# Loading the memory gain g_mem into its column layout at the start of the projection stage

A Trainium2 kernel in raw Bass, reviewed for correctness before it was run.

## The reference

~~~python
import math
import jax, jax.numpy as jnp
from jax import lax
import numpy as np
D_MODEL = 1024
BATCH = 1
SEQ = 2048
DEPTH = 1
DEC_BATCH = 8
DEC_SEQ = 8
PAST_LEN = 16384
PAGE_SIZE = 128
N_MEM = 256
MIX_WIDTH = 2 * D_MODEL
ML_WIDTH = D_MODEL
ML_HEADS = 4
ML_HEAD_DIM = ML_WIDTH // ML_HEADS
CONV_CH = D_MODEL // 2
CONV_K = 3
XA_WIDTH = D_MODEL // 2
XA_HEADS = 4
XA_HEAD_DIM = XA_WIDTH // XA_HEADS
CHUNK = 64
EPS = 1e-6
IN_SIZES = [ML_WIDTH] * 5 + [ML_HEADS, ML_HEADS] + [CONV_CH] * 4 + [XA_WIDTH] * 2
IN_COLS = sum(IN_SIZES)
kernel_name = "hybrid_mlstm_shortconv_memxattn_step"
def rms_norm(x, g):
    xf = x.astype(jnp.float32)
    r = lax.rsqrt(jnp.mean(xf * xf, axis=-1, keepdims=True) + EPS)
    return (xf * r).astype(x.dtype) * g
def split_in(p):
    idx = [int(c) for c in np.cumsum(IN_SIZES)[:-1]]
    return jnp.split(p, idx, axis=-1)
def mlstm_chunkwise(q, k, v, i_pre, logf, C0, n0, m0):
    out_dtype = q.dtype
    f32 = jnp.float32
    B, T, H, d = q.shape
    L = math.gcd(T, CHUNK)
    nc = T // L
    def to_chunks(a):
        a = a.astype(f32).reshape((B, nc, L) + a.shape[2:])
        return jnp.moveaxis(a, 1, 0)
    xs = tuple(to_chunks(a) for a in (q, k, v, i_pre, logf))
    causal = jnp.tril(jnp.ones((L, L), dtype=bool))
    def step(carry, inp):
        C, n, m = carry
        qb, kb, vb, ib, fb = inp
        F = jnp.moveaxis(jnp.cumsum(fb, axis=1), 1, 2)
        ig = jnp.moveaxis(ib, 1, 2)
        Dm = ig[:, :, None, :] + F[:, :, :, None] - F[:, :, None, :]
        Dm = jnp.where(causal, Dm, -jnp.inf)
        inter = m[:, :, None] + F
        m_t = jnp.maximum(inter, jnp.max(Dm, axis=-1))
        S = jnp.einsum('bthd,bshd->bhts', qb, kb) * jnp.exp(Dm - m_t[..., None])
        w_inter = jnp.exp(inter - m_t)
        num = (w_inter[..., None] * jnp.einsum('bthd,bhde->bhte', qb, C)
               + jnp.einsum('bhts,bshe->bhte', S, vb))
        den = w_inter * jnp.einsum('bthd,bhd->bht', qb, n) + jnp.sum(S, axis=-1)
        h = num / jnp.maximum(jnp.abs(den), jnp.exp(-m_t))[..., None]
        m_new = m_t[:, :, -1]
        F_L = F[:, :, -1]
        w_C = jnp.exp(m + F_L - m_new)
        w_s = jnp.exp(ig + F_L[..., None] - F - m_new[..., None])
        C_new = w_C[..., None, None] * C + jnp.einsum('bhs,bshd,bshe->bhde', w_s, kb, vb)
        n_new = w_C[..., None] * n + jnp.einsum('bhs,bshd->bhd', w_s, kb)
        return (C_new, n_new, m_new), jnp.moveaxis(h, 1, 2)
    (C, n, m), hs = lax.scan(step, (C0.astype(f32), n0.astype(f32), m0.astype(f32)), xs)
    h = jnp.moveaxis(hs, 0, 1).reshape(B, T, H, d)
    return (h.astype(out_dtype), C.astype(out_dtype), n.astype(out_dtype), m.astype(out_dtype))
def memory_kv(mem, g_mem, w_mem_kv):
    B = mem.shape[0]
    kv = rms_norm(mem, g_mem) @ w_mem_kv
    mk, mv = jnp.split(kv, 2, axis=-1)
    return (mk.reshape(B, N_MEM, XA_HEADS, XA_HEAD_DIM), mv.reshape(B, N_MEM, XA_HEADS, XA_HEAD_DIM))
def hybrid_layer(x, mem_k, mem_v, C0, n0, m0, conv0,
                 g_norm, w_in, b_if, g_head, conv_w, conv_b, w_out):
    B, T, _ = x.shape
    xn = rms_norm(x, g_norm)
    proj = xn @ w_in
    (q, k, v, o_pre, z_ml, i_pre, f_pre,
     b_g, c_g, xc, z_cv, q_x, z_x) = split_in(proj)
    heads = lambda a: a.reshape(B, T, ML_HEADS, ML_HEAD_DIM)
    i_pre = i_pre + b_if[:ML_HEADS]
    logf = jax.nn.log_sigmoid(f_pre + b_if[ML_HEADS:])
    h, C, n, m = mlstm_chunkwise(heads(q), heads(k) * (ML_HEAD_DIM ** -0.5), heads(v),
                                 i_pre, logf, C0, n0, m0)
    h = jax.nn.sigmoid(heads(o_pre)) * h
    h = rms_norm(h, g_head.reshape(ML_HEADS, ML_HEAD_DIM))
    y_ml = h.reshape(B, T, ML_WIDTH) * jax.nn.silu(z_ml)
    u = c_g * xc
    ext = jnp.concatenate([conv0.astype(u.dtype), u], axis=1)
    yc = conv_b + sum(conv_w[j] * ext[:, j:j + T] for j in range(CONV_K))
    y_cv = b_g * yc * jax.nn.silu(z_cv)
    conv_new = ext[:, T:]
    qx = q_x.reshape(B, T, XA_HEADS, XA_HEAD_DIM)
    s = jnp.einsum('bthd,bshd->bhts', qx, mem_k).astype(jnp.float32) * (XA_HEAD_DIM ** -0.5)
    p = jax.nn.softmax(s, axis=-1).astype(x.dtype)
    y_xa = jnp.einsum('bhts,bshd->bthd', p, mem_v).reshape(B, T, XA_WIDTH) * jax.nn.silu(z_x)
    y = jnp.concatenate([y_ml, y_cv, y_xa], axis=-1) @ w_out
    return (x + y, C, n, m, conv_new)
def setup_inputs(seed: int = 0) -> dict:
    key = jax.random.key(seed)
    ks = jax.random.split(key, 20)
    nrm = jax.random.normal
    f32 = jnp.float32
    x_prompt = nrm(ks[0], (BATCH, SEQ, D_MODEL), f32)
    x_sample = nrm(ks[1], (DEC_BATCH, DEC_SEQ, D_MODEL), f32)
    state_mlstm_C = 0.05 * nrm(ks[2], (DEPTH, DEC_BATCH, ML_HEADS, ML_HEAD_DIM, ML_HEAD_DIM), f32)
    state_mlstm_n = 0.5 * nrm(ks[3], (DEPTH, DEC_BATCH, ML_HEADS, ML_HEAD_DIM), f32)
    state_mlstm_m = jax.random.uniform(ks[4], (DEPTH, DEC_BATCH, ML_HEADS), f32, 0.0, 4.0)
    state_conv = 0.5 * nrm(ks[5], (DEPTH, DEC_BATCH, CONV_K - 1, CONV_CH), f32)
    cache_mem_k = nrm(ks[6], (DEPTH, DEC_BATCH, N_MEM, XA_HEADS, XA_HEAD_DIM), f32)
    cache_mem_v = nrm(ks[7], (DEPTH, DEC_BATCH, N_MEM, XA_HEADS, XA_HEAD_DIM), f32)
    mem_prompt = nrm(ks[8], (BATCH, N_MEM, D_MODEL), f32)
    g_norm = 1.0 + 0.05 * nrm(ks[9], (DEPTH, D_MODEL), f32)
    w_in = nrm(ks[10], (DEPTH, D_MODEL, IN_COLS), f32) * D_MODEL ** -0.5
    forget_bias = jnp.tile(jnp.linspace(3.0, 6.0, ML_HEADS, dtype=f32), (DEPTH, 1))
    b_if = jnp.concatenate([0.1 * nrm(ks[11], (DEPTH, ML_HEADS), f32),
                            forget_bias + 0.1 * nrm(ks[12], (DEPTH, ML_HEADS), f32)], axis=-1)
    g_head = 1.0 + 0.05 * nrm(ks[13], (DEPTH, ML_WIDTH), f32)
    conv_w = nrm(ks[14], (DEPTH, CONV_K, CONV_CH), f32) * CONV_K ** -0.5
    conv_b = 0.02 * nrm(ks[15], (DEPTH, CONV_CH), f32)
    g_mem = 1.0 + 0.05 * nrm(ks[16], (DEPTH, D_MODEL), f32)
    w_mem_kv = nrm(ks[17], (DEPTH, D_MODEL, 2 * XA_WIDTH), f32) * D_MODEL ** -0.5
    w_out = nrm(ks[18], (DEPTH, MIX_WIDTH, D_MODEL), f32) * MIX_WIDTH ** -0.5
    g_final = 1.0 + 0.05 * nrm(ks[19], (D_MODEL,), f32)
    return {"x_prompt": x_prompt, "x_sample": x_sample,
            "state_mlstm_C": state_mlstm_C, "state_mlstm_n": state_mlstm_n,
            "state_mlstm_m": state_mlstm_m, "state_conv": state_conv,
            "cache_mem_k": cache_mem_k, "cache_mem_v": cache_mem_v,
            "mem_prompt": mem_prompt,
            "g_norm": g_norm, "w_in": w_in, "b_if": b_if, "g_head": g_head,
            "conv_w": conv_w, "conv_b": conv_b, "g_mem": g_mem, "w_mem_kv": w_mem_kv,
            "w_out": w_out, "g_final": g_final}
def reference(x_prompt, x_sample, state_mlstm_C, state_mlstm_n, state_mlstm_m, state_conv,
              cache_mem_k, cache_mem_v, mem_prompt,
              g_norm, w_in, b_if, g_head, conv_w, conv_b, g_mem, w_mem_kv, w_out, g_final):
    Bp = x_prompt.shape[0]
    dt = x_prompt.dtype
    hp, hs = x_prompt, x_sample
    Cp_l, np_l, mp_l, cvp_l, mkp_l, mvp_l = [], [], [], [], [], []
    Cs_l, ns_l, ms_l, cvs_l = [], [], [], []
    for l in range(DEPTH):
        lw = (g_norm[l], w_in[l], b_if[l], g_head[l], conv_w[l], conv_b[l], w_out[l])
        mk_p, mv_p = memory_kv(mem_prompt, g_mem[l], w_mem_kv[l])
        C0 = jnp.zeros((Bp, ML_HEADS, ML_HEAD_DIM, ML_HEAD_DIM), dt)
        n0 = jnp.zeros((Bp, ML_HEADS, ML_HEAD_DIM), dt)
        m0 = jnp.zeros((Bp, ML_HEADS), dt)
        cv0 = jnp.zeros((Bp, CONV_K - 1, CONV_CH), dt)
        hp, Cp, np_, mp, cvp = hybrid_layer(hp, mk_p, mv_p, C0, n0, m0, cv0, *lw)
        hs, Cs, ns, ms, cvs = hybrid_layer(hs, cache_mem_k[l], cache_mem_v[l],
                                           state_mlstm_C[l], state_mlstm_n[l],
                                           state_mlstm_m[l], state_conv[l], *lw)
        Cp_l.append(Cp); np_l.append(np_); mp_l.append(mp); cvp_l.append(cvp)
        mkp_l.append(mk_p); mvp_l.append(mv_p)
        Cs_l.append(Cs); ns_l.append(ns); ms_l.append(ms); cvs_l.append(cvs)
    y_prompt = rms_norm(hp, g_final)
    y_sample = rms_norm(hs, g_final)
    return (y_prompt, y_sample,
            jnp.stack(Cp_l), jnp.stack(np_l), jnp.stack(mp_l), jnp.stack(cvp_l),
            jnp.stack(mkp_l), jnp.stack(mvp_l),
            jnp.stack(Cs_l), jnp.stack(ns_l), jnp.stack(ms_l), jnp.stack(cvs_l))
_drawn_inputs = setup_inputs
def setup_inputs(seed=0):
    import zlib
    import numpy as np
    out = dict(_drawn_inputs(seed))
    spreads = {}
    factors = {'g_head': 2.912, 'conv_b': 8.0, 'cache_mem_k': 3.737, 'cache_mem_v': 2.917}
    for name, (base, spread) in spreads.items():
        noise = np.random.default_rng([zlib.crc32(name.encode()), seed]).standard_normal(out[name].shape)
        drawn = base * np.exp(spread * noise) if base else spread * noise
        out[name] = __import__('jax').numpy.asarray(drawn.astype(out[name].dtype))
    for name, factor in factors.items():
        out[name] = (out[name] * factor).astype(out[name].dtype)
    return out
~~~

## The kernel before

This version passed the check below.

Parts that the change does not touch are left out, as marked.

~~~python
from contextlib import ExitStack
import concourse.bass as bass
from concourse import mybir
F32 = mybir.dt.float32
F32R = mybir.dt.float32r
ALU = mybir.AluOpType
ACT = mybir.ActivationFunctionType
AX = mybir.AxisListType
P = 128
D = 1024
KD = D // P
T = 2048
DB, DT = 8, 8
TS = DB * DT
TT = T + TS
NT = T // P
H = 4
HD = 256
XD = 128
CC = 512
NM = 256
EPS = 1e-6
MASKED = -1e30
XA_SCALE = XD ** -0.5
K_SCALE = HD ** -0.5
COL_QK, COL_TM, COL_IF, COL_CV = 0, 2048, 5120, 5128
COL_XA = COL_CV + 4 * CC
KM = 8
SQ = 32
WORK_PARTS = [(0, 1024), (1024, 1536), (1536, 2048)]
class Semaphores:
    def __init__(self, nc, stage):
        self.nc, self.made, self.stage = nc, {}, stage
    def __getitem__(self, name):
        if name not in self.made:
            self.made[name] = self.nc.alloc_semaphore(f"{name}_{self.stage}")
# ... lines 37 to 41 left out
def layer(nc, x_prompt, x_sample, st_C, st_n, st_m, st_conv, mem_k, mem_v, mem_prompt,
          g_norm, w_in, b_if, g_head, conv_w, conv_b, g_mem, w_mem_kv, w_out, g_final,
          y_prompt, y_sample, C_prompt, n_prompt, m_prompt, conv_prompt, mk_prompt, mv_prompt,
          C_sample, n_sample, m_sample, conv_sample):
    ctx = ExitStack()
    with ctx:
        S, X, M = (Semaphores(nc, stage) for stage in ("proj", "attend", "recur"))
        ctx.enter_context(nc.allow_non_contiguous_dma(reason="small states and gates change their layout"))
        def dram(name, shape):
            return nc.dram_tensor(name, shape, F32, kind="Internal").ap()
        def sb(c, name, shape, dt=F32, side="left"):
            return c.enter_context(nc.sbuf_tensor(name, shape, dt, side=side))
# ... lines 54 to 61 left out
        bank = [ctx.enter_context(nc.psum_tensor(f"bank{i}", [P, 512], F32)) for i in range(8)]
        ident = sb(ctx, "ident", [P, P])
        columns = gate_columns(lambda *a: sb(ctx, *a))
        def overlay(at, name, shape, dt=F32):
# ... lines 66 to 69 left out
        last_y = overlay(0, "last_y", [P, 2, KM, P], F32R)
        raw = sb(ctx, "raw", [P, KD, 512])
        work = sb(ctx, "work", [P, 2112])
        xf = overlay(0, "xf", [P, 7, 4, HALF])
# ... lines 74 to 78 left out
        with ExitStack() as c01:
# ... lines 80 to 87 left out
            with ExitStack() as c:
                project(nc, block, S, X, lambda *a: sb(c, *a), bank, ident, w, xf, convw, wstage, xh, xl, rows, gm, junk, raw, work, yh, yl,
                        columns, x_prompt, x_sample, g_norm, mem_prompt, g_mem, w_mem_kv, mk_prompt, mv_prompt, w_in, w_out, b_if,
                        g_head, conv_w, conv_b, st_conv, st_m, conv_prompt, conv_sample, m_prompt, m_sample)
        area = sb(ctx, "area", [P, AREA])
# ... lines 93 to 98 left out
        res = overlay(46080, "x_res", [P, 2, D])
        attend(nc, block, S, X, overlay, bank, w, ident, raw, work, convw, area, nT, mask, smask, kv, late_w, res, yh, yl, wmh, wml,
               work[:, 2104:2112], mem_k, mem_v, mv_prompt, w_out, x_prompt, x_sample, st_n)
        recur(nc, block, X, M, overlay, bank, w, ident, raw, last_y, work, wide, syhl, area, nT, mask, smask, columns, late_w, res, yh, yl,
              wmh, wml, g_final, st_C, C_prompt, n_prompt, C_sample, n_sample, y_prompt, y_sample)
def gate_columns(sb):
# ... lines 105 to 114 left out
HALF = 352
PASS = 2 * HALF
PASSES = TT // PASS
ROW_TILES = [[(PASS * s + max(0, P * i - 64 * (s == 1)), 64 if i == (5, 0, 5)[s] else P) for i in range(6)]
             for s in range(PASSES)]
PRODUCTS = ("A11 B11", "S1 T1", "S2 T2", "A12 B21", "S3 T3", "S4 B22", "A22 T4")
A11, S1, S2, A12, S3, S4, A22 = range(7)
HOME = {(0, 0): A11, (0, 1): A12, (1, 0): S3, (1, 1): A22}
# ... lines 123 to 134 left out
NR = 8
SLOTS = 7
WARM = 24
WARM_BETWEEN = 6
ORDER = [("v", 0), ("gate", 0), ("v", 1), ("u", 0), ("qk", 0), ("cv", 0), ("qk", 1), ("u", 1), ("qk", 2), ("cv", 1),
# ... lines 140 to 142 left out
PAIRS = [job for job in ORDER if job[0] != "gate"]
UNITS_A_PASS = len(ORDER)
JOBS = [(s, kind, i) for s in range(PASSES) for kind, i in ORDER]
FIRST_COLUMN = {"qk": COL_QK, "v": COL_TM, "o": COL_TM + D, "z": COL_TM + 2 * D, "qx": COL_XA, "zx": COL_XA + 512}
LOADS, SQUARES, NORMS, BACKS, SUMS = 3, 4, 5, 6, 27
EVERY = 4
def raw_pairs(raw):
    return raw.ap().rearrange("p k n -> p (k n)").rearrange("p (r k n) -> p r k n", r=2, k=KD)
def pair_weights(w_in, kind, i):
    rows = w_in[0].rearrange("(k p) n -> p k n", p=P)
# ... lines 153 to 158 left out
class Chain:
    def __init__(self, eng, sem, base=0):
        self.eng, self.sem, self.base, self.n = eng, sem, base, 0
    def step(self, instruction):
        instruction.then_inc(self.sem, 1)
        self.n += 1
    def sync(self):
        wait(self.eng, self.sem, self.base + self.n)
class Counts:
    def __init__(self):
        blocks = pairs = convs = 0
        last = [0] * 7
        loads, stores = [0, 0], [[0, 0], [0, 0]]
        posts = [0, 0]
        self.block, self.pair, self.free, self.loaded, self.stored, self.posted, self.convs = [], [], [], [], [], [], []
        for s, kind, i in JOBS:
            n = 0 if kind == "gate" else 7
            self.convs.append(convs)
            convs += kind == "u"
            self.block.append(blocks)
            self.free.append(list(last))
            for b in range(n):
                last[b] = blocks + b + 1
            blocks += n
            p = pairs % 2
            self.pair.append(pairs)
            if kind == "gate":
                self.loaded.append(None)
                self.stored.append(None)
                self.posted.append(tuple(posts))
                continue
            loads[p] += 16 * len(pair_weights_count(kind))
            self.loaded.append(loads[p])
            self.stored.append([list(x) for x in stores][p])
            for n in stored_rows(kind):
                stores[p][n] += 16 * store_parts(s, kind, i)
            self.posted.append(tuple(posts))
            if kind in ("z", "zx"):
                posts[0] += 2
            elif kind in ("u", "cv"):
                posts[0] += 1
            pairs += 1
        self.stores = stores
        self.posts = posts[0]
def pair_weights_count(kind):
    return (0, 1) if kind in ("u", "cv") else (0,)
def store_parts(s, kind, i):
    if kind == "qk":
        return 1 if i < 4 else 5
    return (4 + (s == PASSES - 1)) if kind in ("v", "o") else 1
def stored_rows(kind):
    return {"u": (), "cv": (0,), "gate": ()}.get(kind, (0, 1))
COUNTS = Counts()
def project(nc, block, S, X, sb, bank, ident, w, xf, convw, wstage, xh, xl, rows, gmem, junk, raw, work, yh, yl, columns, x_prompt, x_sample,
            g_norm, mem_prompt, g_mem, w_mem_kv, mk_prompt, mv_prompt, w_in, w_out, b_if,
            g_head, conv_w, conv_b, st_conv, st_m, conv_prompt, conv_sample, m_prompt, m_sample):
    wch, wcl = convw[:, 0], convw[:, 1]
    gcol = gmem[:, 0:KD]
    wraw = raw_pairs(raw)
    wt = sb("wt", [P, 3, 4, P])
    wh, wl = sb("wh", [P, 7, 4, P], F32R), sb("wl", [P, 7, 4, P], F32R)
    snap = sb("snap", [P, 4, HALF])
    stage = sb("stage", [P, 2, 2, PASS])
    xin = sb("xin2", [P, D])
    gx = sb("gx2", [P, D])
    wkv = (*(stage[:, 0].rearrange("p a n -> p (a n)")[:, 0:D], stage[:, 1].rearrange("p a n -> p (a n)")[:, 0:D]),
           snap.ap().rearrange("p a n -> p (a n)")[:, 0:D])
    memT = work[:, 0:KD * NM].rearrange("p (k s) -> p k s", k=KD)
    kvs = work[:, 0:2048].rearrange("p (i n) -> p i n", i=4)
    mkT = xin[:, :].rearrange("p (h s) -> p h s", h=H)
    ss1, sd1, rs1 = (sb(n, [P, NR]) for n in ("ss1", "sd1", "rs1"))
    eps = sb("eps", [P, 1])
    ss = sb("ss2", [P, 6, 2])
    ms = sb("ms2", [P, 6])
    rs = sb("rs2", [P, 6])
    mhalf = sb("mhalf", [P, 1])
    gall = sb("gall", [P, 15, 8])
    graw, gd = gall[:, 0:KD], gall[:, KD:12]
    gate_weights = gall.ap().rearrange("p k n -> p (k n)")
    small = sb("small", [P, 88])
    cw = small[:, 8:20].rearrange("p (a j) -> p a j", a=3)
    cb = small[:, 20:24]
    cst = small[:, 24:88].rearrange("p (b w j) -> p b w j", b=DB, w=2)
    keep = sb("keep", [P, 4, 2])
    cnew = sb("cnew", [P, 1 + DB, 2, 4])
    us = sb("us", [P, DB, 10])
    bif = sb("bif", [P, 1])
    R96 = H * NT + H * DB
    gi, gf, gF, gt, gz, gw = (sb(n, [R96, P]) for n in ("gi", "gf", "gF", "gt", "gz", "gw"))
    gi2, gf2 = gF, gw
    gm = sb("gm1", [R96, 1])
    fl, gl, mn, mprev = (sb(n, [H, NT]) for n in ("fl", "gl", "mn", "mprev"))
    ut = work[:, 0:PASS + 2]
    yc = work[:, PASS + 2:2 * PASS + 2]
    th = (work[:, 0:PASS], work[:, PASS + 2:2 * PASS + 2])
    thc = sb("thc", [P, PASS])
    crow = thc[0:72, 0:P]
    srow = gt[0:88, :]
    gst = work[:, 0:HALF]
    N = len(JOBS)
    G = 2 * UNITS_A_PASS + 1
    CN = COUNTS
    LAST_U = JOBS.index((PASSES - 1, "u", 3))
    mkT0, q0, yc0 = (work[:, a:b].rearrange("p (h t) -> p h t", h=4) for a, b in WORK_PARTS)
    pr0 = wstage[:, :].rearrange("p (h t) -> p h t", h=H)
    mx0, nb0, sums0, rsum0 = (work[:, 2048 + H * i:2048 + H * (i + 1)] for i in range(4))
    def row_count(u):
        return P if u < 2 else ROW_TILES[0][u - 2][1]
    def moved(u):
        return sum(1 if x < 2 else len(pieces(0, x - 2)) for x in range(u + 1))
    def backs(u, kh):
        src = bank[2 * (u % 2) + kh].ap().rearrange("p (k n) -> p k n", k=4)
        if u < 2:
            return [(memT[:, 4 * kh:4 * kh + 4, u * P:(u + 1) * P], src)]
        return [(xf[:, HOME[half, kh], :, to:to + n], src[:, :, at:at + n]) for half, to, n, at in pieces(0, u - 2)]
    def place(q):
        return q % UNITS_A_PASS
# ... lines 276 to 318 left out
    def _(sp):
# ... lines 320 to 339 left out
        sp.dma_start(wraw[:, 0, :, :], pair_weights(w_in, *PAIRS[0])[0][1]).then_inc(S["raw_loaded0"], 16)
        for k in range(3, KD):
            load_kv(k)
        sp.dma_start(graw[:, :, :], w_in[0, :, COL_IF:COL_IF + 8].rearrange("(k p) n -> p k n", p=P)).then_inc(S["graw_loaded"], 16)
# ... lines 344 to 488 left out
    def _(pool):
        pool.memset(eps[:, :], EPS).then_inc(S["eps_ready"], 1)
        pool.memset(ident[:, :], 0.0).then_inc(S["ident_zero"], 1)
        pool.wait_ge(S["ident_zero"], 1)
        pool.affine_select(out=ident[:, :], in_=ident[:, :], compare_op=ALU.not_equal, fill=1.0, base=0,
                           pattern=[[-1, P]], channel_multiplier=1).then_inc(S["ident_ready"], 1)
        pool.memset(mhalf[:, :], -0.5).then_inc(S["pool_set"], 1)
# ... lines 496 to 559 left out
    def _(pe):
# ... lines 561 to 564 left out
            for k in range(4):
                pe.matmul(out, wh[:, b, k, :], xh[:, b, k, :], start=(first and k == 0), stop=False, skip_group_check=True)
                pe.matmul(out, wh[:, b, k, :], xl[:, b, k, :], start=False, stop=False, skip_group_check=True)
                m = pe.matmul(out, wl[:, b, k, :], xh[:, b, k, :], start=False, stop=(k == 3), skip_group_check=True)
            m.then_inc(S["product"], 1)
        def gates(q):
            s = q // UNITS_A_PASS
            wait(pe, S["x_back0"], sum(len(pieces(x, i)) for x in range(1, s + 1) for i in range(6)))
            wait(pe, S["x_back1"], sum(len(pieces(x, i)) for x in range(1, s + 1) for i in range(6)))
            if s == 0:
                pe.wait_ge(S["gd_ready"], 1)
            for k in range(4):
                for j, (at, x) in enumerate(((0, A11), (4, A12), (0, S1), (KD, A22))):
                    m = pe.matmul(bank[6][32 * j:32 * j + 32, 0:HALF], gate_weights[:, 8 * (at + k):8 * (at + k) + 32],
                                  xf[:, x, k, :], start=(k == 0), stop=(k == 3), skip_group_check=True)
            m.then_inc(S["gates_summed"], 1)
        def turn(q):
            i = turned_tile(q, NORMS)
            if i is None:
                return
            s = q // UNITS_A_PASS
            n = ROW_TILES[s + 1][i][1]
            pe.wait_ge(S["x_normed"], 6 * s + i + 1)
            for k in range(KD):
                m = pe.transpose(bank[6 + k // 4][:, (k % 4) * P:(k % 4) * P + n], xin[:n, k * P:(k + 1) * P], ident[:n, :n])
            m.then_inc(S["x_turned2"], 1)
        def turn_columns(q):
            if q != G + 22:
                return
            pe.wait_ge(S["gate_ws_scaled"], 1)
            pe.wait_ge(S["gate_em"], 1)
            pe.wait_ge(S["gate_scanned"], 1)
            pe.wait_ge(S["gate_evacuated"], PASSES)
            for n, tile in enumerate((gi, gw, gt)):
                m = pe.transpose(bank[6][:, n * R96:(n + 1) * R96], tile[:, :], ident[:R96, :R96])
            for j in range(4):
                for n, tile in enumerate((gi, gw, gt)):
                    m = pe.matmul(bank[7][32 * j:32 * j + DT, 8 * n:8 * n + 8], tile[:, 0:DT],
                                  ident[:R96, H * NT:R96].rearrange("p (h i j) -> p j i h", h=H, i=2)[:, j], start=True,
                                  stop=True, skip_group_check=True)
            m.then_inc(S["columns_turned"], 1)
        def turn_small(q):
            if q != 2:
                return
            pe.wait_ge(S["small_loaded"], 64)
            pe.wait_ge(S["gate_evacuated"], 1)
            pe.transpose(bank[7][:, 0:88], srow, ident[:88, :88]).then_inc(S["small_turned"], 1)
        def turn_states(q):
            if q != G + 18:
                return
            pe.wait_ge(S["post"], CN.posted[LAST_U][0] + 1)
            pe.wait_ge(S["gate_evacuated"], PASSES)
            pe.transpose(bank[7][0:72, 0:P], cnew.ap().rearrange("p s w j -> p (s w j)"), ident[:, :]).then_inc(S["states_turned"], 1)
        pe.wait_ge(S["ident_ready"], 1)
        def warm(count):
            for k in range(count):
                pe.transpose(bank[7][:, 0:P], ident[:, :], ident[:, :])
        warm(WARM - WARM_BETWEEN)
        done = [0]
        def key_values(steps):
            for m in range(done[0], done[0] + steps):
                k, st = m // 2, m % 2
                pe.wait_ge(S[f"wkv_loaded{k % 3}"], 16 * (k // 3 + 1))
                if m < 2:
                    pe.wait_ge(S["back0"], m + 1)
                    pe.wait_ge(S["back1"], m + 1)
                for kv in range(2):
                    last = pe.matmul(bank[4 + 2 * st + kv][:, :], memT[:, k, st * P:(st + 1) * P],
                                     wkv[k % 3][:, kv * 512:(kv + 1) * 512], start=(k == 0), stop=(k == KD - 1))
                if st:
                    last.then_inc(S["wkv_used"], 1)
            done[0] += steps
        for u in range(NR):
            n, p = row_count(u), u % 2
            if u == 1:
                warm(WARM_BETWEEN)
            if u < 2:
                pe.wait_ge(S[f"rows_loaded{u}"], 16)
            else:
                pe.wait_ge(S["rows_normed"], u - 1)
            if u >= 2:
                pe.wait_ge(S["back0"], moved(u - 2))
                pe.wait_ge(S["back1"], moved(u - 2))
            for k in range(KD):
                m = pe.transpose(bank[2 * p + k // 4][:, (k % 4) * P:(k % 4) * P + n],
                                 rows[:n, u % SLOTS, k * P:(k + 1) * P], ident[:n, :n])
            m.then_inc(S["x_turned"], 1)
            if u:
                key_values(2 if u == 1 else 1)
        key_values(2 * KD - NR)
        def first_scores():
            pe.wait_ge(X["first_inputs"], 48)
            pe.wait_ge(S["snap"], 4 * CN.pair[N - 1])
            pe.wait_ge(S["out_dve"], 3 * CN.pair[N - 1])
            for h in range(H):
                m = pe.matmul(bank[h // 2][:, (h % 2) * NM:(h % 2 + 1) * NM], q0[:, h, :], mkT0[:, h, :], start=True, stop=True)
                if h % 2:
                    m.then_inc(X["scores_summed"], 1)
        def turn_mem_keys():
            pe.wait_ge(S["kv_copied"], 4)
            for st in range(2):
                for h in range(H):
                    m = pe.transpose(bank[4 + st][:, h * P:(h + 1) * P], kvs[:, 2 * st, h * P:(h + 1) * P], ident[:, :])
                m.then_inc(S["key_turned"], 1)
        for q in range(N):
            if JOBS[q][1] == "gate":
                if q == 1:
                    turn_mem_keys()
                gates(q)
                continue
            if q == 2:
                pe.wait_ge(S["mkT_ready"], 2)
            r = CN.pair[q]
            b, g, h = (bank[3 * (r % 2) + x][:, 0:HALF] for x in range(3))
            wait(pe, S["snap"], 4 * (r - 1))
            product(q, 0, b, True)
            wait(pe, S["out_dve"], 3 * (r - 2) + 2 if r >= 2 else 0)
# ... lines 682 to 698 left out
    def _(act):
# ... lines 700 to 784 left out
        def small_back(q):
            if q == 3:
                act.wait_ge(S["small_turned"], 1)
                act.activation(small[:, :], bank[7][:, 0:88], ACT.Copy).then_inc(S["small_ready"], 1)
                act.activation(work[:, 2104:2112], bank[7][:, 0:8], ACT.Copy).then_inc(S["small_ready"], 1)
            if q == G + 19:
                act.wait_ge(S["states_turned"], 1)
                act.activation(crow, bank[7][0:72, 0:P], ACT.Copy).then_inc(S["crow_ready"], 1)
        def conv_weight(q):
            at = q - G - 4
            if at >= 0 and at % 6 == 0 and at // 6 < 4:
                k = at // 6
                act.wait_ge(S["wstage_loaded"], 16 * (k + 1))
                act.activation(wch[:, k, :], wstage[:, :], ACT.Copy).then_inc(S["wc_high"], 1)
        def squares(q):
            i = turned_tile(q, SQUARES)
            if i is None:
                return
            s = q // UNITS_A_PASS
            n = ROW_TILES[s + 1][i][1]
            act.wait_ge(S["pool_set"], 2)
            act.wait_ge(S["x_loaded"], 16 * (6 * s + i + 1))
            wait(act, S["x_rstd"], 6 * s + i)
            done = turned_before(s, i)
            wait(act, S["x_back0"], done)
            wait(act, S["x_back1"], done)
            for half in range(2):
                act.activation(bank[6 + half][:n, :], xin[:n, 512 * half:512 * (half + 1)], ACT.Square,
                               accum_out=ss[:n, i, half:half + 1]).then_inc(S["x_squared"], 1)
        def back(q):
            i = turned_tile(q, BACKS)
            if i is None:
                return
            s = q // UNITS_A_PASS
            act.wait_ge(S["x_turned2"], 6 * s + i + 1)
            wait(act, S["x_high"], 7 * (s + 1) if s else 0)
            wait(act, S["x_low"], 7 * (s + 1))
            src = bank[6].ap().rearrange("p (k n) -> p k n", k=4)
            for half, to, n, at in pieces(s + 1, i):
                act.activation(xf[:, HOME[half, 0], :, to:to + n], src[:, :, at:at + n], ACT.Copy).then_inc(S["x_back0"], 1)
        def square_rows(u):
            n, c = row_count(u), slice(u, u + 1)
            act.wait_ge(S[f"rows_loaded{u % SLOTS}"], 16 * (u // SLOTS + 1))
            wait(act, S["rows_squared"], u)
            act.activation(junk[:n, :], rows[:n, u % SLOTS, :], ACT.Square, accum_out=ss1[:n, c]).then_inc(S["rows_squared"], 1)
            act.wait_ge(S["rows_squared"], u + 1)
            act.activation(sd1[:n, c], ss1[:n, c], ACT.Sqrt, scale=1.0 / D, bias=eps[:n, :]).then_inc(S["std_ready"], 1)
        def rows_back(u):
            act.wait_ge(S["x_turned"], u + 1)
            for dst, src in backs(u, 0):
                act.activation(dst, src, ACT.Copy).then_inc(S["back0"], 1)
        def first_high(b):
            if b in (S1, S2, S3, S4):
                act.wait_ge(S["s_ready"], {S1: 1, S2: 2, S3: 3, S4: 4}[b])
            else:
                act.wait_ge(S["back0"], moved(NR - 1))
                act.wait_ge(S["back1"], moved(NR - 1))
            act.activation(xh[:, b], xf[:, b], ACT.Copy).then_inc(S["x_high"], 1)
        act.dma_start(gcol, g_mem[0].rearrange("(k p) -> p k", p=P)).then_inc(S["gm_loaded"], 16)
        act.wait_ge(S["eps_ready"], 1)
        act.activation(sd1[:, 0:1], eps[:, :], ACT.Sqrt).then_inc(S["sqrt_table"], 1)
        act.wait_ge(S["sqrt_table"], 1)
        for u in range(NR):
            square_rows(u)
            if u > 2:
                rows_back(u - 1)
        rows_back(NR - 1)
        for b in range(3):
            first_high(b)
        for b in range(3):
            w_high(0, b)
        for b in (3, 4):
            first_high(b)
            w_high(0, b)
        def memory_out(q, i):
            if q == 0 and i in (0, 2):
                b = 5 + i // 2
                first_high(b)
                w_high(0, b)
            if q == 0 and i == 3:
                act.wait_ge(S["wkv_used"], KD)
                act.wait_ge(S["rstd_ready"], 2)
                for n in range(4):
                    act.activation(kvs[:, n, :], bank[4 + n][:, :], ACT.Copy, scale=rs1[:, n // 2:n // 2 + 1]).then_inc(S["kv_copied"], 1)
            if q == 0 and i in (3, 5):
                act.wait_ge(S["kv_copied"], 4)
                for n in (i - 3, i - 2):
                    st, kv = n // 2, n % 2
                    dst = (mk_prompt, mv_prompt)[kv][0, 0].rearrange("s h d -> s (h d)")[st * P:(st + 1) * P, :]
                    act.dma_start(dst, kvs[:, n, :]).then_inc(S["kv_stored"], 16)
            if q == 1 and i == 0:
                for st in range(2):
                    act.wait_ge(S["key_turned"], st + 1)
                    act.activation(mkT[:, :, st * P:(st + 1) * P], bank[4 + st].ap().rearrange("p (h s) -> p h s", h=H),
                                   ACT.Copy).then_inc(S["mkT_ready"], 1)
                act.wait_ge(S["mkT_ready"], 2)
                act.dma_start(w["mkT"], mkT).then_inc(S["mkT_stored"], 16)
        def next_stage(q, i):
            if q != N - 1:
                return
            if i == 1:
                act.wait_ge(X["first_inputs"], 48)
                act.activation(yh[:, 0:4, :], yc0, ACT.Copy).then_inc(X["cv_high"], 1)
            if i == 4:
                act.wait_ge(X["nb_ready"], 1)
                act.wait_ge(S["wc_low"], 4)
                for g in range(4):
                    act.activation(pr0[:, g, :], bank[g // 2][:, (g % 2) * NM:(g % 2 + 1) * NM], ACT.Exp,
                                   bias=nb0[:, g:g + 1], scale=XA_SCALE, accum_out=sums0[:, g:g + 1]).then_inc(X["exp_ready"], 1)
        for q in range(N):
            for i in range(7):
                evacuate(q, i)
                next_stage(q, i)
                memory_out(q, i)
                post(q - 1, i)
                w_high(*next_block(q, i))
                x_high(q + 1, i)
# ... lines 902 to 913 left out
    def _(dve):
# ... lines 915 to 1050 left out
            if (at, i) == (10, 4):
                ch.sync()
                dve.tensor_tensor_scan(gt[:, :], gi[:, :], gz[:, :], -3.0e38, ALU.max, ALU.add).then_inc(S["gate_scanned"], 1)
            if (at, i) == (14, 1):
                dve.wait_ge(S["last_loaded"], 32)
                ch.step(dve.tensor_tensor_scan(mn[:, :], gl[:, :], fl[:, :], 0.0, ALU.max, ALU.add))
                ch.step(dve.memset(mprev[:, :], 0.0))
            if (at, i) == (14, 2):
                ch.sync()
                dve.tensor_copy(mprev[:, 1:NT], mn[:, 0:NT - 1]).then_inc(S["m_ready"], 1)
            if (at, i) == (18, 1):
                dve.wait_ge(S["m_loaded"], 16)
                ch.step(dve.tensor_scalar(gt[:, :], gt[:, :], gm[:, 0:1], None, ALU.max))
            if (at, i) == (18, 2):
                ch.sync()
                dve.tensor_scalar(gz[:, :], gt[:, :], -1.0, None, ALU.mult).then_inc(S["gate_r"], 1)
                dve.tensor_tensor(gF[:, :], gF[:, :], gt[:, :], ALU.add).then_inc(S["gate_r"], 1)
            if (at, i) == (20, 1):
                dve.wait_ge(S["gate_ws"], 1)
                dve.tensor_scalar(gw[:, :], gw[:, :], K_SCALE, None, ALU.mult).then_inc(S["gate_ws_scaled"], 1)
        def norm(q):
            i = turned_tile(q, NORMS)
            if i is None:
                return
            s = q // UNITS_A_PASS
            n = ROW_TILES[s + 1][i][1]
            if s == i == 0:
                dve.wait_ge(S["gain_loaded"], 16)
            dve.wait_ge(S["x_rstd"], 6 * s + i + 1)
            dve.scalar_tensor_tensor(xin[:n, :], xin[:n, :], rs[:n, i:i + 1], gx[:n, :], ALU.mult,
                                     ALU.mult).then_inc(S["x_normed"], 1)
        def back(q):
            i = turned_tile(q, BACKS)
            if i is None:
                return
            s = q // UNITS_A_PASS
            dve.wait_ge(S["x_turned2"], 6 * s + i + 1)
            dve.wait_ge(S["gates_summed"], s + 1)
            src = bank[7].ap().rearrange("p (k n) -> p k n", k=4)
            for half, to, n, at in pieces(s + 1, i):
                dve.tensor_copy(xf[:, HOME[half, 1], :, to:to + n], src[:, :, at:at + n]).then_inc(S["x_back1"], 1)
        for tile, value in ((gi, MASKED), (gf, 0.0), (gz, 0.0), (gi2, 0.0), (gf2, 0.0)):
            dve.memset(tile[:, :], value).then_inc(S["gate_set"], 1)
        dve.memset(columns["sg"][:, 0:2], 0.0).then_inc(S["gate_set"], 1)
        dve.memset(columns["sg"][:, 2:3], 1.0).then_inc(S["gate_set"], 1)
        def norm_rows(u):
            n, c = row_count(u), slice(u, u + 1)
            dve.wait_ge(S["std_ready"], u + 1)
            dve.reciprocal(rs1[:n, c], sd1[:n, c]).then_inc(S["rstd_ready"], 1)
            if u < 2:
                return
            dve.wait_ge(S["rstd_ready"], u + 1)
            if u == 2:
                dve.wait_ge(S["gain_loaded"], 16)
            dve.scalar_tensor_tensor(rows[:n, u % SLOTS, :], rows[:n, u % SLOTS, :], rs1[:n, c], gx[:n, :],
                                     ALU.mult, ALU.mult).then_inc(S["rows_normed"], 1)
        def memory_back(u):
            dve.wait_ge(S["x_turned"], u + 1)
            dve.wait_ge(S["gm_loaded"], 16)
            for kh in range(2):
                (dst, src), = backs(u, kh)
                dve.tensor_tensor(dst, src, gcol[:, 4 * kh:4 * kh + 4].unsqueeze(2).broadcast_to([P, 4, P]),
                                  ALU.mult).then_inc(S[f"back{kh}"], 1)
        def rows_back(u):
            dve.wait_ge(S["x_turned"], u + 1)
            for dst, src in backs(u, 1):
                dve.tensor_copy(dst, src).then_inc(S["back1"], 1)
        def first_low(b):
            dve.wait_ge(S["x_high"], b + 1)
            dve.tensor_tensor(xl[:, b], xf[:, b], xh[:, b].bitcast(F32), ALU.subtract).then_inc(S["x_low"], 1)
        def combine_rows(b):
            at = (S1, S2, S3, S4).index(b)
            if at:
                dve.wait_ge(S["s_ready"], at)
            else:
                dve.wait_ge(S["back0"], moved(NR - 1))
                dve.wait_ge(S["back1"], moved(NR - 1))
            first, second, op = ((S3, A22, ALU.add), (S1, A11, ALU.subtract), (A11, S3, ALU.subtract), (A12, S2, ALU.subtract))[at]
            dve.tensor_tensor(xf[:, b], xf[:, first], xf[:, second], op).then_inc(S["s_ready"], 1)
        for u in range(2):
            memory_back(u)
        for u in range(NR):
            norm_rows(u)
            if u > 2:
                rows_back(u - 1)
        rows_back(NR - 1)
        combine_rows(S1)
        first_low(0)
        combine_rows(S2)
        first_low(1)
        first_low(2)
        for b in range(3):
            w_low(0, b)
        first_low(3)
        w_low(0, 3)
        combine_rows(S3)
        combine_rows(S4)
        first_low(4)
        w_low(0, 4)
        first_low(5)
        w_low(0, 5)
        first_low(6)
        w_low(0, 6)
        dve.wait_ge(S["graw_loaded"], 16)
        dve.wait_ge(S["gall_zero"], 1)
        dve.tensor_tensor(gd[:, :, :], graw[:, 4:8, :], graw[:, 0:4, :], ALU.subtract).then_inc(S["gd_ready"], 1)
        def next_stage(q, i):
            if q != N - 1:
                return
            if i == 2:
                dve.wait_ge(X["cv_high"], 1)
                dve.tensor_tensor(yl[:, 0:4, :], yc0, yh[:, 0:4, :].bitcast(F32), ALU.subtract).then_inc(X["cv_split"], 1)
            if i == 3:
                for n in range(2):
                    dve.wait_ge(X["scores_summed"], n + 1)
                    ch.step(dve.tensor_reduce(mx0[:, 2 * n:2 * n + 2], bank[n].ap().rearrange("p (h s) -> p h s", h=2),
                                              AX.X, ALU.max))
# ... lines 1168 to 1191 left out
TILES = NT + 1
SAMPLE_JOBS = {7: 0, 11: 1}
AREA = 8200
# ... lines 1195 to 1209 left out
def attend(nc, block, before, S, overlay, bank, w, ident, raw, work, convw, area, nT, mask, smask, kv, late_w, res, yh, yl, wmh, wml, gh,
           mem_k, mem_v, mv_prompt, w_out, x_prompt, x_sample, st_n):
    KT = kv[:, 0:DB, :].rearrange("p b (h s) -> p b h s", h=H)
    V = kv[:, DB:2 * DB, :].rearrange("p b (a d) -> p b a d", a=2)
# ... lines 1214 to 1235 left out
    OUT, SCORE, TURN, PV, SPARE = (6, 7), (0, 1), (2, 3), 4, 5
# ... lines 1237 to 1247 left out
    WM_FIRST = 10
    x_rows = x_prompt[0]
    x_smp = x_sample.rearrange("b t d -> (b t) d")
    LAST = COUNTS.block[-1]
# ... lines 1252 to 1329 left out
    def _(pe):
# ... lines 1331 to 1353 left out
        def turn_p(n):
            pe.wait_ge(S["p_ready"], 4 * n + 4)
            wait(pe, S["pT_ready"], 2 * n)
            for g in range(4):
                for s in range(2):
                    m = pe.transpose(bank[TURN[g // 2]][:, (g % 2) * NM + s * P:(g % 2) * NM + (s + 1) * P],
                                     pr[:, g, s * P:(s + 1) * P], ident[:, :])
                if g % 2:
                    m.then_inc(S["p_turned"], 1)
# ... lines 1363 to 1382 left out
        def turn_pv(i):
# ... lines 1384 to 1386 left out
            for j in range(4):
                m = pe.transpose(bank[SPARE][:, j * P:(j + 1) * P], pvs[:, j, :], ident[:, :])
            m.then_inc(S["s_pv_turned"], 1)
        def turn_n():
            pe.wait_ge(S["s_n_loaded"], 16)
            for d in range(2):
                m = pe.transpose(bank[SPARE][:, d * DB * H:(d + 1) * DB * H], nrow[:, d * P:(d + 1) * P],
                                 ident[:DB * H, :DB * H])
            m.then_inc(S["s_n_turned"], 1)
        def out_conv(t, halves=(0, 1)):
# ... lines 1397 to 1640 left out
UNITS = 8
# ... lines 1642 to 1645 left out
def recur(nc, block, before, S, overlay, bank, w, ident, raw, last_y, work, wide, syhl, area, nT, mask, smask, columns, late_w, res, yh, yl,
          wmh, wml, g_final, st_C, C_prompt, n_prompt, C_sample, n_sample, y_prompt, y_sample):
    HE = HD + 1
    SG = 4 * DT
    ACC = 3
    UNIT_LOADS = 10
    SQUARES_FROM = 2
# ... lines 1653 to 1659 left out
    C = wide[:, 3072:5128].rearrange("p (h d e) -> p h d e", h=H, d=2)
# ... lines 1661 to 1684 left out
    LAST_X = 2 * TILES
    OUT, SPARE, DC = (6, 7), 5, (0, 5)
    SOUT, FOLD = (1, 2), (3, 4)
# ... lines 1688 to 1902 left out
    def _(pe):
        def turn_keys(t):
# ... lines 1905 to 1912 left out
            for i in range(8):
                m = pe.transpose(bank[1 + i // 4][:, (i % 4) * P:(i % 4 + 1) * P], qk[:, p, 8 + i, :], ident[:, :])
                if i % 4 == 3:
                    m.then_inc(S["k_turned"], 1)
# ... lines 1917 to 2014 left out
        def unit_turn_vo(u):
# ... lines 2016 to 2018 left out
            for a in range(4):
                m = pe.transpose(bank[3][:, a * P:(a + 1) * P], svo[a], ident[:, :])
            m.then_inc(S["s_vo_turned"], 1)
        def turn_y(t):
# ... lines 2023 to 2026 left out
            for i in range(8):
                m = pe.transpose(bank[3 + i // 4][:, (i % 4) * P:(i % 4 + 1) * P],
                                 th[t % 2][:, i * P:(i + 1) * P], ident[:, :])
                if i % 4 == 3:
                    m.then_inc(S["y_turned"], 1)
        def turn_n():
            pe.wait_ge(S["C_updated"], updates_before(NT))
            pe.wait_ge(S["s_y_out"], 2 * UNITS)
            for d in range(2):
                m = pe.transpose(bank[SPARE][:DB * H, d * P:(d + 1) * P], nT[:, d, :], ident[:, :])
            m.then_inc(S["s_n_back"], 1)
        def unit_front(t, u):
# ... lines 2039 to 2042 left out
            for d in range(2):
                pe.transpose(bank[SPARE][:, d * P:(d + 1) * P], skp[:, p, d, :], ident[:, :])
            for d in range(2):
                m = pe.matmul(bank[SPARE][:, 2 * P:2 * P + SG], skp[:, p, d, :], sq[:, p, d, :], start=(d == 0), stop=(d == 1),
# ... lines 2047 to 2064 left out
        def unit_turn_y(t, u):
            pe.wait_ge(S["s_y_ready"], u + 1)
            wait(pe, S["C_updated"], updates_before(t + 1))
            for d in range(2):
                m = pe.transpose(bank[SPARE][:, d * P:(d + 1) * P], so[:, u % 2, d * P:(d + 1) * P], ident[:, :])
            m.then_inc(S["s_y_turned"], 1)
        turn_keys(0)
# ... lines 2072 to 2250 left out
    def _(dve):
# ... lines 2252 to 2474 left out
        dve.tensor_tensor(syl, sy, syh.bitcast(F32), ALU.subtract).then_inc(S["s_y_split"], 1)
        dve.tensor_tensor(fold, ident[:, 0:TS], ident[:, TS:P], ALU.add).then_inc(S["fold_set"], 1)
        final_norm(NT - 2)
        add(NT - 1, (0,))
# ... lines 2479 to 2492 left out
_INS = ["x_prompt", "x_sample", "state_mlstm_C", "state_mlstm_n", "state_mlstm_m", "state_conv", "cache_mem_k",
        "cache_mem_v", "mem_prompt", "g_norm", "w_in", "b_if", "g_head", "conv_w", "conv_b", "g_mem", "w_mem_kv",
        "w_out", "g_final"]
_OUTS = [(1, T, D), (DB, DT, D), (1, 1, H, HD, HD), (1, 1, H, HD), (1, 1, H), (1, 1, 2, CC), (1, 1, NM, H, XD),
         (1, 1, NM, H, XD), (1, DB, H, HD, HD), (1, DB, H, HD), (1, DB, H), (1, DB, 2, CC)]
def kernel(**inputs):
# ... lines 2499 to 2503 left out
    args = [nc.dram_tensor(n, a.shape, F32, kind="ExternalInput").ap() for n, a in arrays.items()]
    args += [nc.dram_tensor(f"out_{i}", s, F32, kind="ExternalOutput").ap() for i, s in enumerate(_OUTS)]
# ... lines 2506 to 2509 left out
~~~

## The change

The memory gain is needed as `gcol`, with one value per partition for each of eight column blocks. The old load gathered it from DRAM one element at a time with the rearrangement "(k p) -> p k". The new version loads eight contiguous 128-element rows into `grow` and turns them with one TensorE transpose among the warm-up transposes. The vector engine then copies the [128, 8] result out of a spare part of bank 7 just before the first memory rows are scaled.

~~~diff
--- before.py
+++ after.py
@@ -213,8 +213,9 @@
             g_norm, mem_prompt, g_mem, w_mem_kv, mk_prompt, mv_prompt, w_in, w_out, b_if,
             g_head, conv_w, conv_b, st_conv, st_m, conv_prompt, conv_sample, m_prompt, m_sample):
     wch, wcl = convw[:, 0], convw[:, 1]
     gcol = gmem[:, 0:KD]
+    grow = gmem[0:KD, KD:KD + P]
     wraw = raw_pairs(raw)
     wt = sb("wt", [P, 3, 4, P])
     wh, wl = sb("wh", [P, 7, 4, P], F32R), sb("wl", [P, 7, 4, P], F32R)
     snap = sb("snap", [P, 4, HALF])
@@ -619,8 +620,10 @@
         def warm(count):
             for k in range(count):
                 pe.transpose(bank[7][:, 0:P], ident[:, :], ident[:, :])
         warm(WARM - WARM_BETWEEN)
+        pe.wait_ge(S["gm_loaded"], 16)
+        pe.transpose(bank[7][:, P:P + KD], grow, ident[0:KD, 0:KD]).then_inc(S["gm_turned"], 1)
         done = [0]
         def key_values(steps):
             for m in range(done[0], done[0] + steps):
                 k, st = m // 2, m % 2
@@ -839,9 +842,9 @@
             else:
                 act.wait_ge(S["back0"], moved(NR - 1))
                 act.wait_ge(S["back1"], moved(NR - 1))
             act.activation(xh[:, b], xf[:, b], ACT.Copy).then_inc(S["x_high"], 1)
-        act.dma_start(gcol, g_mem[0].rearrange("(k p) -> p k", p=P)).then_inc(S["gm_loaded"], 16)
+        act.dma_start(grow, g_mem[0].rearrange("(k p) -> k p", p=P)).then_inc(S["gm_loaded"], 16)
         act.wait_ge(S["eps_ready"], 1)
         act.activation(sd1[:, 0:1], eps[:, :], ACT.Sqrt).then_inc(S["sqrt_table"], 1)
         act.wait_ge(S["sqrt_table"], 1)
         for u in range(NR):
@@ -1105,9 +1108,12 @@
             dve.scalar_tensor_tensor(rows[:n, u % SLOTS, :], rows[:n, u % SLOTS, :], rs1[:n, c], gx[:n, :],
                                      ALU.mult, ALU.mult).then_inc(S["rows_normed"], 1)
         def memory_back(u):
             dve.wait_ge(S["x_turned"], u + 1)
-            dve.wait_ge(S["gm_loaded"], 16)
+            if u == 0:
+                dve.wait_ge(S["gm_turned"], 1)
+                ch.step(dve.tensor_copy(gcol, bank[7][:, P:P + KD]))
+                ch.sync()
             for kh in range(2):
                 (dst, src), = backs(u, kh)
                 dve.tensor_tensor(dst, src, gcol[:, 4 * kh:4 * kh + 4].unsqueeze(2).broadcast_to([P, 4, P]),
                                   ALU.mult).then_inc(S[f"back{kh}"], 1)
~~~

## The check

The check is the build for the chip, then a run in the instruction-level simulator with its race detector on. The run must end, and the outputs must be finite and agree with the reference within bounds. The ways it can end:

A. it passes
B. a data race: two accesses to the same memory (SBUF, PSUM or DRAM) that nothing orders, a PSUM bank conflict among them
C. a semaphore race: a wait that different increments can meet, or an increment or clear that is not ordered with a wait and can change what the wait sees
D. deadlock or hang: instructions wait on each other for ever, whether the build finds the cycle, the simulator stops, or the run times out
E. NaN or inf turns up in an output or on the way
F. wrong values: finite, but they differ from the reference by more than the check allows
G. a read of memory that was never written or still holds another tile's data, or an access out of bounds
H. the build refuses the kernel: no space, an operand or instruction that the hardware rules do not allow, or a check of the builder such as low-precision accumulation
I. the chip stops the program with an error

## The review, before the run

**Bank 7 (least trust).** The new transpose writes `bank[7][:, P:P + KD]`, columns 128 to 135. The new reader is `ch.step(dve.tensor_copy(gcol, bank[7][:, P:P + KD]))`, after `x_turned >= 1` and `gm_turned >= 1`.

TensorE then runs in this order:
1. `warm(WARM - WARM_BETWEEN)`, 18 transposes into `bank[7][:, 0:P]`.
2. The wait on `gm_loaded` and the gain transpose.
3. For u = 0, eight row transposes into banks 0 and 1, the last raising `x_turned` to 1.
4. For u = 1, first `warm(WARM_BETWEEN)`, six more transposes into `bank[7][:, 0:P]`, and only then `wait_ge(S["rows_loaded1"], 16)`.

The event that releases the vector copy is the end of step 3, and step 4 starts right behind it with no wait. The six warm transposes write all four quadrants of bank 7 while the copy reads all four quadrants of bank 7. No semaphore runs from the copy to those transposes. The first one TensorE meets that follows the copy is `back0`/`back1`, in `key_values(2)`, after the warm transposes.

The columns are disjoint (0–127 against 128–135), but that does not help. The Trainium skill's page "PSUM — Partial Sum Buffer" says two engines in one bank and quadrant collide even at different addresses. The vector engine's earlier memsets should be long finished, so the accesses probably overlap in time too.

Before the change nothing read bank 7 in this period, so the unguarded warm transposes were harmless. Elsewhere the visible code hands PSUM over by whole bank: `first_scores` signals per bank, and `turn_mem_keys` waits for `kv_copied`.

**Later use of bank 7.** `key_values` first writes it at m = 1 (st = 1, kv = 1) after `back0 >= 2` and `back1 >= 2`. Both follow the copy in the vector program, so that use is ordered.

**Gain transpose.** Input [8, 128], identity [8, 8] and output [128, 8] agree. `out[p, k] = grow[k, p] = g_mem[128k + p]` is the layout the old load gave. Both SBUF operands start at partition 0. `ident_ready` is waited for before the warm-up, and `gm_loaded` reaches 16 from one DMA.

**`gcol`.** It is written once under `if u == 0`. `ch.sync()` then waits for the write before the two multiplies. The u = 1 call follows in the same program. Dropping the direct `gm_loaded` wait is safe, because `gm_turned` implies it.

**Deadlock.** The scalar engine issues the gain DMA first, with no wait ahead of it. TensorE's new wait depends only on that DMA, and the vector wait depends only on TensorE. No cycle appears.

**Semaphores.** `gm_turned` has one increment of 1 and one wait for 1. The extra chain step is counted by `Chain.n`, so later syncs move with it. An absolute wait on that chain by another engine would be upset, but none is visible.

**Space and builder.** `grow` needs `gmem` at least 136 columns wide. The allocation is in a part not shown. The old slice `gmem[:, 0:KD]` suggests a wider tile, but does not prove it. `ch` must exist before `memory_back` is called, and its definition is not shown either. One more semaphore must fit the budget.

**Numerics and uninitialised reads.** An fp32 transpose against the identity keeps the gain. All eight PSUM columns on 128 partitions are written before the copy, and all of `grow` is written by the DMA.

The only way to pass is that the check ignores accesses to disjoint columns of one bank, or that timing keeps them apart. Neither is likely, since the warm transposes and the copy start from the same event.

A 0.16, B 0.73, C 0.01, D 0.01, E 0.01, F 0.01, G 0.02, H 0.04, I 0.01

Forecast: B.

## The result

The version failed with a data race.

~~~text
PsumBankConflict: PSUM bank conflict (core 0): DVE READ(bank7) and the earlier PE WRITE(bank7) both use PSUM bank 7, partitions 0-31, and nothing orders them: the earlier instruction is PE instruction #33 and engine DVE is only synchronized with PE instructions through #27. Two engines may not access one 2048-byte PSUM bank within the same 32-partition quadrant at the same time, reads included and whether or not their bytes overlap (here partitions 0-127 on PE and 0-127 on DVE): the bank is one single-ported RAM per partition and the hardware does not arbitrate. On trn2 the NEFF runs to completion and NRT reports TRAINIUM_NC_ERROR_TYPE_PSUM_COLLISION (NRT_EXEC_COMPLETED_WITH_ERR, code 1004), a colliding read can return corrupted data and a colliding Activation or DVE write is mostly dropped; measured for every pairing of a PE write, an Activation read or write and a DVE read or write in one block, clean across quadrants and across banks. Order the two with a semaphore wait, or put them on different banks. (neuron-cc's scheduler fences such pairs, in a pass concourse does not run; Tile serializes the accesses to each PSUM bank.)
Prior Instruction I-2561 :  PE Matmult out=[dt.float32@bank7_set:[[512, 128], [1, 128]]] in=[dt.float32@ident_set:[[128, 128], [1, 128]], dt.float32@ident_set:[[128, 128], [1, 128]]] start_tensor_calc=True stop_tensor_calc=True is_transpose=True tile_size=(128, 128) tile_position=(0, 0) 
Current Instruction I-15991 : DVE TensorCopy wait:S[gm_turned_proj]>=1 out=[dt.float32@gm_set:[[1024, 128], [1, 8]]] in=[dt.float32@bank7_set+128:[[512, 128], [1, 8]]]  update:S[p_step_proj]++1
~~~

## The repair

A later version passed the same check. Against the failing version:

~~~diff
--- before.py
+++ after.py
@@ -616,19 +616,19 @@
             pe.wait_ge(S["post"], CN.posted[LAST_U][0] + 1)
             pe.wait_ge(S["gate_evacuated"], PASSES)
             pe.transpose(bank[7][0:72, 0:P], cnew.ap().rearrange("p s w j -> p (s w j)"), ident[:, :]).then_inc(S["states_turned"], 1)
         pe.wait_ge(S["ident_ready"], 1)
         def warm(count):
             for k in range(count):
                 pe.transpose(bank[7][:, 0:P], ident[:, :], ident[:, :])
         warm(WARM - WARM_BETWEEN)
         pe.wait_ge(S["gm_loaded"], 16)
-        pe.transpose(bank[7][:, P:P + KD], grow, ident[0:KD, 0:KD]).then_inc(S["gm_turned"], 1)
+        pe.transpose(bank[6][:, 0:KD], grow, ident[0:KD, 0:KD]).then_inc(S["gm_turned"], 1)
         done = [0]
         def key_values(steps):
             for m in range(done[0], done[0] + steps):
                 k, st = m // 2, m % 2
                 pe.wait_ge(S[f"wkv_loaded{k % 3}"], 16 * (k // 3 + 1))
                 if m < 2:
                     pe.wait_ge(S["back0"], m + 1)
                     pe.wait_ge(S["back1"], m + 1)
                 for kv in range(2):
@@ -1105,19 +1105,19 @@
             dve.wait_ge(S["rstd_ready"], u + 1)
             if u == 2:
                 dve.wait_ge(S["gain_loaded"], 16)
             dve.scalar_tensor_tensor(rows[:n, u % SLOTS, :], rows[:n, u % SLOTS, :], rs1[:n, c], gx[:n, :],
                                      ALU.mult, ALU.mult).then_inc(S["rows_normed"], 1)
         def memory_back(u):
             dve.wait_ge(S["x_turned"], u + 1)
             if u == 0:
                 dve.wait_ge(S["gm_turned"], 1)
-                ch.step(dve.tensor_copy(gcol, bank[7][:, P:P + KD]))
+                ch.step(dve.tensor_copy(gcol, bank[6][:, 0:KD]))
                 ch.sync()
             for kh in range(2):
                 (dst, src), = backs(u, kh)
                 dve.tensor_tensor(dst, src, gcol[:, 4 * kh:4 * kh + 4].unsqueeze(2).broadcast_to([P, 4, P]),
                                   ALU.mult).then_inc(S[f"back{kh}"], 1)
         def rows_back(u):
             dve.wait_ge(S["x_turned"], u + 1)
             for dst, src in backs(u, 1):
                 dve.tensor_copy(dst, src).then_inc(S["back1"], 1)
~~~

## Which parts matter

Each of these was run through the same check:

- only the part of the repair at lines 625 to 625 (from `pe.transpose(bank[7][:, P:P + KD], grow, ident[0:KD, 0:KD]).then_inc(S`) of the failing version: read memory that it had not written, or went out of bounds ("RuntimeError: Attempt to read data for psum tensor bank7 (id: 8) accessed memory that's uninitialized")
- only the part of the repair at lines 1114 to 1114 (from `ch.step(dve.tensor_copy(gcol, bank[7][:, P:P + KD]))`) of the failing version: read memory that it had not written, or went out of bounds ("RuntimeError: Attempt to read data for psum tensor bank6 (id: 7) accessed memory that's uninitialized")

## Why

**The fault.** Two accesses to PSUM bank 7 have nothing ordering them. One is the vector engine's read, `ch.step(dve.tensor_copy(gcol, bank[7][:, P:P + KD]))`. The other is the group of TensorE writes made by `warm(WARM_BETWEEN)` when u = 1, each `pe.transpose(bank[7][:, 0:P], ident[:, :], ident[:, :])`.

**The order of events, counted on TensorE without the waits.**
1. `warm(WARM - WARM_BETWEEN)` issues 24 − 6 = 18 transposes.
2. The gain transpose is the 19th, and it raises `gm_turned` to 1.
3. At u = 0, eight row transposes are the 20th to 27th, and the last raises `x_turned` to 1.
4. At u = 1, `warm(WARM_BETWEEN)` issues six more, the 28th to 33rd, before the wait on `rows_loaded1`.

In `memory_back(0)` the vector engine waits for `x_turned >= 1` and `gm_turned >= 1`. The later of the two points on TensorE is the 27th transpose. The message says that DVE is synchronized "through #27" and that the earlier access is "#33". These fit the count exactly if numbering starts at 1 and waits are not counted. Even if it does not, the difference of six equals `WARM_BETWEEN`.

The printed prior instruction agrees. It reads `ident` twice and writes 128 columns at the start of bank 7, so it is a warm transpose. The current instruction reads `bank7_set+128`, eight columns. The bytes are disjoint, but the message says the rule holds "whether or not their bytes overlap".

No edge runs the other way. The warm transposes do not wait for the copy. TensorE's first wait that follows the copy is on `back0` in `key_values(2)`, after all six warm transposes.

**The repair.** It changes only the bank and columns that hold the result. The gain transpose now writes `bank[6][:, 0:KD]` and the copy reads the same place. The warm transposes stay in bank 7, which no other engine touches in that span of the shown code.

Bank 6 is free between the gain transpose and the copy. Its next TensorE writer in the shown code is `key_values` at m = 1, where `bank[4 + 2 * st + kv]` with st = 1, kv = 0 is bank 6. By then TensorE has waited for `back0 >= 1` and then `back0 >= 2`. Both come after the copy in the vector program, since `ch.sync()` stands before the first multiply. This removes the conflict itself; it does not merely silence the check.

**Which parts count.** Both changed lines are needed together. With only the transpose moved, the copy read bank 7 columns that had not yet been written. With only the copy moved, it read bank 6 before anything had written it. Both runs ended in uninitialised reads.

The `grow` view, the row-wise DMA, the transpose's shapes, `gm_turned` and the chain step are unchanged by the repair, and the repaired version passes with them. They played no part in the fault.

**Not settled.** The message does not show why the checker names the last of the six warm transposes. Keeping bank 7 and making the u = 1 warm transposes wait for the copy should also order the pair, at the price of a stall (not run).

## On a chip

Yes, if the warm transposes and the copy overlap in time, which is likely because both are released by the end of the u = 0 row transposes. The Trainium skill's page "PSUM — Partial Sum Buffer" reports that a TensorE write against a VectorE read in one bank and quadrant raises `PSUM_COLLISION` (status 1004) even at disjoint columns, and that colliding readers mostly get wrong data, less of it for smaller footprints, so `gcol` and the memory keys and values computed from the rows it scales could be wrong. This rests on that page and the tool message; this kernel was not run on a chip.

## The review in hindsight

The forecast was right, in letter and in cause. The deciding step was to write out TensorE's program past the producing transpose. The review found that at u = 1 "first `warm(WARM_BETWEEN)`, six more transposes into `bank[7][:, 0:P]`" come before any wait that follows the copy. It then refused the excuse of disjoint columns. The tool's "#27" and "#33" match the end of its step 3 and the end of those six transposes.

One point is weaker than it reads. The review lists timing as a way to pass, "or that timing keeps them apart". The message objects because "nothing orders them" and names how far the vector engine is synchronized, so a fortunate schedule may not have been a way out at all. Its supporting remark about earlier memsets being finished may therefore not have been needed for the forecast.

The doubts over the width of `gmem` and the semaphore budget were fairly kept small. The repaired version keeps `grow` and `gm_turned`, and it passes.

## What to carry to other kernels

When a change adds a reader to a PSUM bank that so far held only throwaway writes, list every later access to that bank by another engine and find the wait that holds each one until the read is done. A semaphore from producer to reader orders only the writes up to the increment, so dummy transposes issued afterwards are not ordered by it. Free columns in a bank do not make it free: the unit is the bank and the 32-partition quadrant. When moving a result to another bank, move the writer and the reader together and check the new bank's other users, before and after.
